# A change to a kernel

A Trainium2 kernel in raw Bass. Each change is traced through the code before it is run; then its result is given, and at the end why.

## The inputs

From the reference program:

~~~python
D_MODEL = 1024
BATCH = 1
SEQ = 1024
DEPTH = 2
DEC_BATCH = 8
DEC_SEQ = 4
PAST_LEN = 2048
PAGE_SIZE = 128
RET_HEADS = 4
RET_QK_DIM = D_MODEL // RET_HEADS
RET_V_DIM = 2 * RET_QK_DIM
RET_CHUNK = 128
SWA_HEAD_DIM = 64
SWA_Q_HEADS = D_MODEL // SWA_HEAD_DIM
SWA_KV_HEADS = 4
SWA_GROUP = SWA_Q_HEADS // SWA_KV_HEADS
WINDOW = 128
SWA_BLOCK = WINDOW
D_FF = 4 * D_MODEL
ROPE_THETA = 10000.0
EPS = 1e-6
NEG_INF = -1e30
N_RET = (DEPTH + 1) // 2
N_SWA = DEPTH // 2
kernel_name = "hybrid_retention_swa_sink_decoder_step"
_drawn_inputs = setup_inputs
def setup_inputs(seed: int = 0) -> dict:
    key = jax.random.key(seed)
    ks = jax.random.split(key, 16)
    f32 = jnp.float32
    nrm = lambda k, shape, scale: jax.random.normal(k, shape, f32) * scale
    L = min(WINDOW, PAST_LEN)
    ret_in = 2 * RET_HEADS * RET_QK_DIM + 2 * RET_HEADS * RET_V_DIM
    swa_in = (SWA_Q_HEADS + 2 * SWA_KV_HEADS) * SWA_HEAD_DIM
    return {
        "x_prompt": nrm(ks[0], (BATCH, SEQ, D_MODEL), 1.0),
        "x_sample": nrm(ks[1], (DEC_BATCH, DEC_SEQ, D_MODEL), 1.0),
        "state_ret": nrm(ks[2], (N_RET, DEC_BATCH, RET_HEADS, RET_QK_DIM, RET_V_DIM), 0.5),
        "cache_swa_k": nrm(ks[3], (N_SWA, DEC_BATCH, L, SWA_KV_HEADS, SWA_HEAD_DIM), 1.0),
        "cache_swa_v": nrm(ks[4], (N_SWA, DEC_BATCH, L, SWA_KV_HEADS, SWA_HEAD_DIM), 1.0),
        "norm_mix": 1.0 + nrm(ks[5], (DEPTH, D_MODEL), 0.1),
        "norm_ffn": 1.0 + nrm(ks[6], (DEPTH, D_MODEL), 0.1),
        "ret_w_in": nrm(ks[7], (N_RET, D_MODEL, ret_in), D_MODEL ** -0.5),
        "ret_w_out": nrm(ks[8], (N_RET, RET_HEADS * RET_V_DIM, D_MODEL), (RET_HEADS * RET_V_DIM) ** -0.5),
        "swa_w_qkv": nrm(ks[9], (N_SWA, D_MODEL, swa_in), D_MODEL ** -0.5),
        "swa_q_norm": 1.0 + nrm(ks[10], (N_SWA, SWA_HEAD_DIM), 0.1),
        "swa_k_norm": 1.0 + nrm(ks[11], (N_SWA, SWA_HEAD_DIM), 0.1),
        "swa_sinks": nrm(ks[12], (N_SWA, SWA_Q_HEADS), 1.0),
        "swa_w_o": nrm(ks[13], (N_SWA, SWA_Q_HEADS * SWA_HEAD_DIM, D_MODEL), (SWA_Q_HEADS * SWA_HEAD_DIM) ** -0.5),
        "ffn_w_up": nrm(ks[14], (DEPTH, D_MODEL, D_FF), D_MODEL ** -0.5),
        "ffn_w_down": nrm(ks[15], (DEPTH, D_FF, D_MODEL), D_FF ** -0.5),
    }
def setup_inputs(seed=0):
    import zlib
    import numpy as np
    out = dict(_drawn_inputs(seed))
    spreads = {}
    factors = {'swa_q_norm': 6.26, 'swa_sinks': 8.0}
    for name, (base, spread) in spreads.items():
        noise = np.random.default_rng([zlib.crc32(name.encode()), seed]).standard_normal(out[name].shape)
        drawn = base * np.exp(spread * noise) if base else spread * noise
        out[name] = __import__('jax').numpy.asarray(drawn.astype(out[name].dtype))
    for name, factor in factors.items():
        out[name] = (out[name] * factor).astype(out[name].dtype)
    return out
~~~

## The kernel

This version passes the check below. Parts that the changes do not touch are left out, as marked.

~~~python
import numpy as np
import concourse.bass as bass
from concourse import mybir
from contextlib import ExitStack
F32 = mybir.dt.float32
F32R = mybir.dt.float32r
ALU = mybir.AluOpType
ACT = mybir.ActivationFunctionType
AX = mybir.AxisListType
P = 128
D = 1024
SEQ = 1024
NB, NT = 8, 4
NS = NB * NT
TOK = SEQ + NS
TB, NTB = 352, 3
DT = D // P
RH, DK, DV = 4, 256, 512
CH = SEQ // P
PAST = 2048
WIN = 128
HD = 64
KVH = 4
NPAIR, GR = 2, 4
# ... lines 25 to 27 left out
NEG = -1e30
THETA = 10000.0
KG = 4
RING = 4
# ... lines 32 to 38 left out
N_SLABS = FFN1_SLAB + FFC * FFN_SLABS
RET_MT, FFN_MT, SWA_MT = 12 + DT, 4 + DT, 6 + DT
# ... lines 41 to 46 left out
C_ID, C_ONE, C_GAIN = 0, P, 2 * P
C_EPS = C_GAIN + 4 * DT
C_BM = C_EPS + 1
C_QN, C_KN, C_QX, C_KX = (C_BM + NB + i for i in range(4))
C_SINK = C_KX + 1
# ... lines 52 to 58 stand in the diff
    with ExitStack() as ctx:
        base = (nc.sbuf_base + 31) // 32 * 32
        def at(name, offset, shape, dt):
            return nc.alloc_sbuf_tensor_at(name, shape, dt, offset=base + offset)
        TT = TOK * 4
        o_x, o_hhi, o_hlo = 0, DT * TT, 2 * DT * TT
        o_ahi = 3 * DT * TT
# ... lines 66 to 71 left out
        o_work = (o_cst + 4 * C_N + 31) // 32 * 32
        x = at("x", o_x, [P, DT, TOK], F32)
        hhi = at("hhi", o_hhi, [P, DT, TOK], F32R)
        hlo = at("hlo", o_hlo, [P, DT, TOK], F32R)
# ... lines 76 to 80 left out
        rst = at("rst", o_rst, [P, TOK], F32)
        cst = at("cst", o_cst, [P, C_N], F32)
        ident = cst[:, C_ID:C_ID + P]
        ones = cst[:, C_ONE:C_ONE + P]
        eps = cst[:, C_EPS:C_EPS + 1]
# ... lines 86 to 92 left out
        o_r = o_v + (CH + 1) * DV * 4
        s_ret = at("s_ret", o_r, [P, 2, DV], F32)
        sc_t = at("sc_t", o_r + 4096, [P, 2, P], F32)
        k_tok = at("k_tok", o_r + 5120, [P, 2, DK], F32)
# ... lines 97 to 102 stand in the diff
        k4 = at("k4", o_r + 11072, [P, 2, 4, NS], F32)
        v4 = at("v4", o_ahi, [P, 4, 4, NS], F32)
        o_t = at("o_t", o_ahi, [P, 4, TOK], F32)
        tmp = at("tmp", o_alo, [P, 4, TOK], F32)
        s0 = at("s0", o_alo, [P, 4, 2, DV], F32)
        sq = at("sq", o_work, [P, 2, TOK], F32)
        ssum = at("ssum", o_work + 2 * TT, [P, TOK], F32)
        relu = at("relu", o_work + 4 * TT, [P, 2, TOK], F32)
        a2 = at("a2", o_work + 6 * TT, [P, 2, TOK], F32)
        q_a = at("q_a", o_work, [P, GR, TOK], F32)
        k_z = at("k_z", o_work + 4 * TT, [P, 2, TOK], F32)
        o_a = o_work + 6 * TT
        v_a = at("v_a", o_a, [P, CH + 1, P], F32)
        acst = at("acst", o_a + 4608, [P, A_N], F32)
        ast = at("ast", o_a + 4608 + 4 * A_N, [P, 96], F32)
        o_b = o_a + 4992 + 4 * A_N
        kc = at("kc", o_b, [P, NB, P], F32)
        vc = at("vc", o_b + 4096, [P, NB, P], F32)
        nk = at("nk", o_b + 8192, [P, 2, P], F32)
        vt_a = at("vt_a", o_b + 9216, [P, TOK], F32)
# ... lines 123 to 136 stand in the diff
        w_in = [sem(f"w_in{i}") for i in range(RING)]
        w_hi = sem("w_hi")
        w_lo = sem("w_lo")
        slab_used = sem("slab_used")
        mt_free = sem("mt_free")
# ... lines 142 to 144 left out
        h_hi = sem("h_hi")
# ... lines 146 to 154 stand in the diff
        dve_seq = sem("dve_seq")
# ... lines 156 to 180 left out
        ac_in = sem("ac_in")
# ... lines 182 to 191 stand in the diff
        nk_kept = sem("nk_kept")
# ... lines 193 to 195 left out
        kct_kept = sem("kct_kept")
# ... lines 197 to 220 left out
        def bank_set(m):
            return ps[:, 3 * (m % 2):3 * (m % 2) + NTB, 0:TB]
        def blocks(tile):
            return tile.rearrange("p (b t) -> p b t", b=NTB)
        HU = 2 * CH
        def turned(p, k):
# ... lines 227 to 232 stand in the diff
                for i in range(a, b):
# ... lines 234 to 281 left out
            sp.dma_start(acst[:, :], attn_consts).then_inc(ac_in, 16)
            for p in range(NPAIR):
# ... lines 284 to 287 left out
                feats = slice(2 * p * HD, (2 * p + 2) * HD)
                if p:
                    sp.wait_ge(os_done, p)
# ... lines 291 to 297 stand in the diff
                    sp.dma_start(vs_out[:, 0:WIN - NT, :], cache_v[:, NT:WIN, :]).then_inc(swa_out, 16)
                slabs(quad, 15, 19)
                sp.wait_ge(av_kept, 3 * (p + 1))
                sp.dma_start(vp_out[:, feats], v_a[:, CH - 1, :]).then_inc(swa_out, 16)
# ... lines 302 to 304 left out
                sp.wait_ge(nk_kept, 4 * (p + 1))
                sp.dma_start(kp_out[:, feats], nk[:, 0, :]).then_inc(swa_out, 16)
# ... lines 307 to 316 left out
            sp.wait_ge(swa_out, 16 * (2 + NPAIR * (2 + 2 * NB)))
# ... lines 318 to 321 left out
        def _(pool):
            def sum_squares(phase):
                for k in range(DT):
                    n = phase * DT + k
# ... lines 326 to 332 stand in the diff
                        pool.tensor_tensor(ssum[:, :], ssum[:, :], sq[:, k % 2, :], ALU.add).then_inc(sum_done, 1)
# ... lines 334 to 336 left out
            for p in range(NPAIR):
# ... lines 338 to 353 left out
        def _(act):
            def split(quad, a, b, last=N_SLABS):
                for i in range(a + LEAD, b + LEAD):
                    if isinstance(quad, int) and 4 * quad + i >= last:
                        continue
                    act.wait_ge(w_in[i % RING], 16 * (quad + i // RING + 1))
                    if not (isinstance(quad, int) and 4 * quad + i < RING):
                        act.wait_ge(slab_used, quad * 4 + (i - RING + 1))
                    act.copy(whi[:, i % RING, :], wraw[:, i % RING, :]).then_inc(w_hi, 1)
            def gain_x(k, phase):
                g = C_GAIN + phase * DT + k
                act.mul(hhi[:, k, :], x[:, k, :], cst[:, g:g + 1]).then_inc(h_hi, 1)
                n = phase * DT + k
# ... lines 367 to 378 stand in the diff
                act.wait_ge(x_in[k], 16)
                gain_x(k, 0)
            def keep_v(h, e):
                for half in range(2):
                    act.wait_ge(v_turned, h * 9 + (2 * e + half + 1))
                    act.copy(v_tok[:, 4 * half:4 * half + 4, e * P:(e + 1) * P],
                             ps[:, 6 + half, :].rearrange("p (c f) -> p c f", c=4)).then_inc(v_kept, 1)
# ... lines 386 to 390 left out
            def norm_o(h, c):
# ... lines 392 to 406 left out
                act.mul(o_tok[0:rows, :], ps[0:rows, bank, :], stat[0:rows, 3:4]).then_inc(o_kept, 1)
            def ret_head(h, first, last):
                quad = h * (RET_SLABS // 4)
# ... lines 410 to 416 stand in the diff
                    if e:
# ... lines 418 to 420 left out
                act.copy(v_smp[:, :], ps[:, 4, :]).then_inc(v_kept, 1)
# ... lines 422 to 439 left out
            def ffn(c, slab0, mt0, a0, up0, phase, next_phase):
                quad = c * (FFN_SLABS // 4) + slab0 // 4
                for m in range(4):
# ... lines 443 to 449 stand in the diff
                    act.wait_ge(a2_done, up + 1)
                    act.copy(ahi[:, m, :], a2[:, m % 2, :]).then_inc(a_hi, 1)
                for m in range(DT):
                    split(quad, 8 + m, 9 + m)
                    if next_phase is not None:
                        act.wait_ge(mt_free, c * FFN_MT + (mt0 + 4 + m + 1))
                        gain_x(m, next_phase)
            def mlp(slab0, mt0, a0, up0, phase, next_phase):
                ffn(0, slab0, mt0, a0, up0, phase, None)
                with act.Fori(1, FFC - 1) as c:
# ... lines 460 to 472 stand in the diff
                    for a, b in ((0, HD // 2), (HD // 2, 0)):
                        act.dma_start(zr[half + a:half + a + HD // 2, m % 2, :],
                                      z_a[half + b:half + b + HD // 2, m % 2, :]).then_inc(zr_in[m % 2], 16)
                act.activation(zz[:, :], z_a[:, m % 2, :], ACT.Square).then_inc(zz_done, 1)
            def exponentials(u, k):
                slot, lo = u % 4, P if k < 2 else 0
                st = 32 + 16 * slot
                act.wait_ge(m_ready, u + 1)
                for j in range(GR):
                    act.activation(p_a[:, slot, j, lo:], p_a[:, slot, j, lo:], ACT.Exp,
                                   bias=ast[:, st + j:st + j + 1], accum_out=ast[:, st + 4 + j:st + 5 + j]
                                   ).then_inc(p_done, 1)
                act.activation(ast[:, st + 8:st + 12], ast[:, st + 8:st + 12], ACT.Exp).then_inc(p_done, 1)
            def keep_out(u, k):
# ... lines 487 to 489 left out
                act.copy(q_a[rows, :, c * P:(c + 1) * P],
                         ps[rows, 6 + k % 2, :].rearrange("p (r t) -> p r t", r=GR)).then_inc(out_kept, 1)
            def pair(p):
# ... lines 493 to 512 stand in the diff
                    act.wait_ge(swa_out, 16 * (2 + p * (2 + 2 * NB)))
# ... lines 514 to 533 stand in the diff
                        keep_out(u - 2, k - 2)
                    if k + 1 < HU:
                        exponentials(u + 1, k + 1)
# ... lines 537 to 539 left out
                    act.copy(pt_a[:, u % 2, 1, :], ps[:, 5, :]).then_inc(pt1_kept, 1)
# ... lines 541 to 561 left out
        def _(dve):
            def split(quad, a, b, last=N_SLABS):
                for i in range(a + LEAD, b + LEAD):
                    if isinstance(quad, int) and 4 * quad + i >= last:
                        continue
                    dve.wait_ge(w_hi, quad * 4 + (i + 1))
                    dve.tensor_tensor(wlo[:, i % RING, :], wraw[:, i % RING, :], f32(whi[:, i % RING, :]),
                                      ALU.subtract).then_inc(w_lo, 1)
            def gain_x(k, phase):
                g = C_GAIN + phase * DT + k
# ... lines 572 to 581 stand in the diff
            def add_x(k, m, slab_end):
                dve.wait_ge(slab_used, slab_end)
                dve.tensor_tensor(blocks(x[:, k, :]), bank_set(m), blocks(x[:, k, :]), ALU.add).then_inc(mt_free, 1)
            split(0, -LEAD, 0)
            for k in range(DT):
                gain_x(k, 0)
            N_SEQ = 12 + (CH + 1) + 1 + 3 + 2
# ... lines 589 to 762 left out
            total = [RH * N_SEQ]
            def chain(ins):
                total[0] += 1
# ... lines 766 to 791 stand in the diff
                st = 32 + 16 * slot
                dve.wait_ge(s_done, u + 1)
                if k >= 4:
                    dve.wait_ge(pt_done, turned(p, k - 3))
                scores = ps[:, 2 * (k % 2):2 * (k % 2) + 2, :].rearrange("p b (j n) -> p (b j) n", j=2)
                mask = acst[:, A_MASK + lo:A_MASK + 2 * P].unsqueeze(1).to_broadcast([P, GR, 2 * P - lo])
                dve.scalar_tensor_tensor(out=p_a[:, slot, :, lo:], in0=scores[:, :, lo:], scalar=HD ** -0.5,
                                         in1=mask, op0=ALU.mult, op1=ALU.add).then_inc(s_kept, 1)
                dve.wait_ge(s_kept, u + 1)
                sink = cst[:, C_SINK + PH * p + GR * (k % 2):C_SINK + PH * p + GR * (k % 2) + GR]
                chain(dve.tensor_reduce(ast[:, st + 12:st + 16], p_a[:, slot, :, lo:], AX.X, ALU.max))
                chain(dve.tensor_tensor(ast[:, st + 4:st + 8], ast[:, st + 12:st + 16], sink, ALU.max))
                chain(dve.tensor_scalar(ast[:, st:st + 4], ast[:, st + 4:st + 8], -1.0, None, ALU.mult))
                dve.tensor_tensor(ast[:, st + 8:st + 12], ast[:, st:st + 4], sink, ALU.add).then_inc(m_ready, 1)
            def denominators(p, k):
                u = p * HU + k
                st = 32 + 16 * (u % 4)
                dve.wait_ge(p_done, 5 * (u + 1))
                chain(dve.tensor_tensor(ast[:, st + 4:st + 8], ast[:, st + 4:st + 8], ast[:, st + 8:st + 12], ALU.add))
# ... lines 811 to 817 stand in the diff
                                    q_a[part, :, SEQ:TOK].rearrange("p r (b t) -> p r b t", b=NB)
                                    ).then_inc(qbd_ready, 1)
                dve.wait_ge(sm_in, 16 * (p + 1))
# ... lines 821 to 827 stand in the diff
                dve.wait_ge(sas_kept, 3 * (p + 1))
                sink = cst[0:NS, C_SINKS + p:C_SINKS + p + 1]
                chain(dve.tensor_reduce(ast[0:NS, 0:8], sa[0:NS, :, :], AX.X, ALU.max))
                chain(dve.tensor_scalar(ast[0:NS, 8:16], ast[0:NS, 0:8], sink, -1.0, ALU.max, ALU.mult))
# ... lines 832 to 839 left out
            def sample_out(p):
                dve.wait_ge(os_done, p + 1)
                for s in range(2):
                    part = slice(HD * s, HD * (s + 1))
                    view = ps[part, 7, 0:NB * NS].rearrange("p (b n) -> p b n", b=NB)[:, :, 16 * s:16 * s + 16]
                    dve.tensor_copy(q_a[part, :, SEQ:TOK].rearrange("p r (b t) -> p r b t", b=NB),
                                    view.rearrange("p b (r t) -> p r b t", r=GR)).then_inc(os_kept, 1)
# ... lines 847 to 872 stand in the diff
                        dve.tensor_copy(pt_a[:, u % 2, 0, :], ps[:, 4, :]).then_inc(pt0_kept, 1)
                    if k == 1:
                        sample_out(p)
                for r in range(GR):
                    dve.wait_ge(a_hi, SWA_A + 4 * p + r + 1)
                    dve.tensor_tensor(alo[:, r, :], q_a[:, r, :], f32(ahi[:, r, :]), ALU.subtract).then_inc(a_lo, 1)
# ... lines 879 to 890 left out
        def _(pe):
# ... lines 892 to 899 left out
            def product(m, mt, quad, i0, n_slabs, hi, lo, k_ready=None, between=None):
                for s in range(n_slabs):
                    i = i0 + s
                    pe.wait_ge(w_lo, quad * 4 + (i + 1))
                    if s == 0 and not (isinstance(mt, int) and mt < 2):
                        pe.wait_ge(mt_free, mt - 1)
                    for k in range(KG):
                        if k_ready is not None:
                            pe.wait_ge(k_ready[0], k_ready[1] + (s * KG + k + 1))
                        mm = passes(m, i % RING, s, k, hi, lo, s == 0 and k == 0, s == n_slabs - 1 and k == KG - 1)
                    mm.then_inc(slab_used, 1)
                    if between is not None:
                        between(s)
            def products(m, mt, quad, i0, a0):
                for j in range(2):
                    pe.wait_ge(w_lo, quad * 4 + (i0 + j + 1))
                    pe.wait_ge(mt_free, mt + (j - 1))
# ... lines 917 to 921 left out
                for j in range(2):
# ... lines 923 to 936 stand in the diff
                    if e:
                        pe.wait_ge(v_kept, h * 9 + (2 * e + half - 1))
                    for c in range(4):
                        t = (4 * half + c) * P
                        mm = pe.transpose(ps[:, 6 + half, c * P:(c + 1) * P], tmp[:, e, t:t + P], ident)
                    mm.then_inc(v_turned, 1)
            def scores(h, c):
                i = h * (CH + 1) + c
                rows = NS if c == CH else P
                tok = slice(c * P, c * P + rows)
# ... lines 947 to 994 left out
            def sample_heads(h):
# ... lines 996 to 999 left out
                for b in range(NB):
# ... lines 1001 to 1004 left out
                    bank = 6 * (b % 2)
# ... lines 1006 to 1009 left out
                    for j in range(2):
                        mm = pe.matmul(ps[:, bank + j, :], k_sel[:, b, j * P:(j + 1) * P], v_smp[:, :],
                                       start=True, stop=True)
                    mm.then_inc(sts_done, 1)
# ... lines 1014 to 1016 left out
            def ret_head(h, first):
# ... lines 1018 to 1026 stand in the diff
                turn_v(h, 3)
                pe.wait_ge(four_ready, 2 * (h + 1))
                for e in range(4):
                    mm = pe.transpose(ps[:, 4, e * P:(e + 1) * P], v4[:, e, :, :].rearrange("p r t -> p (r t)"), ident)
                mm.then_inc(v_turned, 1)
# ... lines 1032 to 1046 left out
            def ffn(c, slab0, mt0, a0, phase):
                quad = c * (FFN_SLABS // 4) + slab0 // 4
# ... lines 1049 to 1075 stand in the diff
                for half in range(2):
                    for b in range(4):
                        mm = pe.transpose(ps[:, 6 + half, b * P:(b + 1) * P], kc[:, 4 * half + b, :], ident)
                    mm.then_inc(kct_done, 1)
            def sample_scores(p):
                pe.wait_ge(qbd_ready, 2 * (p + 1))
# ... lines 1082 to 1090 stand in the diff
                pe.wait_ge(sa_ready, p + 1)
                for b in range(NB):
                    pe.transpose(ps[:, 7, b * NS:(b + 1) * NS], sa[0:NS, b, 0:P], ident[0:NS, 0:NS])
                for b in range(NB, 2 * NB):
                    mm = pe.transpose(ps[0:NS, 7, b * NS:(b + 1) * NS], sa[0:NS, b - NB, P:KEYS],
                                      ident[0:NS, 0:NS])
                mm.then_inc(pts_done, 1)
            def sample_out(p):
                pe.wait_ge(pts_kept, 2 * (p + 1))
                for b in range(NB):
                    out = ps[:, 7, b * NS:(b + 1) * NS]
                    pe.matmul(out, vc[:, b, :], pts[:, 0, b, :], start=True, stop=False)
                    mm = pe.matmul(out, v_a[0:NS, CH, :], pts[0:NS, 1, b, :], start=False, stop=True)
                mm.then_inc(os_done, 1)
            def block_scores(p, k):
                u, c, s = p * HU + k, k // 2, k % 2
                if k >= 2:
                    pe.wait_ge(s_kept, u - 1)
                lo = P if c == 0 else 0
                keys = slice((c - 1) * P + lo, (c + 1) * P)
                for r in range(GR):
                    col = (r % 2) * 2 * P
                    mm = pe.matmul(ps[:, 2 * s + r // 2, col + lo:col + 2 * P], q_a[:, r, c * P:(c + 1) * P],
                                   k_z[:, s, keys], start=True, stop=True)
                mm.then_inc(s_done, 1)
# ... lines 1116 to 1126 left out
            def block_out(p, k):
# ... lines 1128 to 1134 left out
                for t in range(0 if c else 1, 2):
                    mm = pe.matmul(ps[:, 6 + s, :], v_a[:, c - 1 + t, :], pt_a[:, u % 2, t, :],
                                   start=(t == 0 or c == 0), stop=(t == 1))
                mm.then_inc(pv_done, 1)
            def pair(p):
                n = SWA_SLAB + p * SWA_SLABS
                mt = SWA_MT0 + p * SWA_MT
# ... lines 1142 to 1176 stand in the diff
                    elif k == 1:
# ... lines 1178 to 1191 left out
    half = [np.arange(0, D // 2), np.arange(D // 2, D)]
# ... lines 1193 to 1215 left out
    half = width // 2
    inv = np.float32(THETA) ** (-np.arange(half, dtype=np.float32) / np.float32(half))
# ... lines 1218 to 1220 left out
def _constants():
# ... lines 1222 to 1229 left out
    scale = DK ** -0.5
# ... lines 1231 to 1237 left out
    cols[:, C_BM:C_BM + NB] = np.tile(seq, 4)[:, None] == np.arange(NB)
    masks = np.zeros((RH, P, P + NS), np.float32)
    for h in range(RH):
        masks[h, :, :P] = np.where(i[None, :] >= i[:, None], np.exp(-(i + 1.0) * lg[h])[:, None] * scale, 0.0)
# ... lines 1242 to 1250 stand in the diff
    s_mask[:, :, :WIN] = np.where((d >= 0) & (d < WIN), 0.0, NEG)[:, None, :]
    for b in range(NB):
        for j in range(NT):
            s_mask[tq >= j, b, WIN + NT * b + j] = 0.0
# ... lines 1255 to 1263 left out
    cols, masks, decays, attn, s_mask, tables, attn_tables = _constants()
    gains = [inputs["norm_mix"][0], inputs["norm_ffn"][0], inputs["norm_mix"][1], inputs["norm_ffn"][1]]
    for phase, g in enumerate(gains):
# ... lines 1267 to 1302 left out
~~~

## The check

Each version is built for the chip and then run in the instruction-level simulator with its race detector on. The run must end, and the outputs must be finite and agree with the reference within bounds. A version can fail by a data race, a semaphore race, a deadlock, NaN or inf, wrong values, a read of memory that it has not written, or a refusal by the build. The simulator fills memory that was never written with NaN and refuses most reads of bytes that still belong to an earlier tile. The race detector takes semaphore waits and drains, with what follows from them, as order. Queue order serves between TensorE's matmuls and transposes, except in the row-tile case below; on another engine it does not order a compute instruction's write after an earlier compute instruction's read, whatever the distance. It also counts as data races, when nothing orders them, two engines on one PSUM bank and 32-partition quadrant, reads included; two matmuls from different row tiles of one tiling mode into one bank and quadrant; and two Pool instructions in which different Q7 cores both read or both write the same 16 partitions, the cores being counted from each operand's start partition. A wait on an engine's compute instruction covers its earlier compute instructions. Most reads of SBUF or PSUM bytes last written under another tensor's name are refused, padding included.

## Change 1, to the kernel above

~~~diff
--- before.py
+++ after.py
@@ -52,7 +52,7 @@
 C_SINKS = C_SINK + NPAIR * PH
 C_N = C_SINKS + NPAIR
 H_QDEC, H_KDEC, H_CDEC, H_QDS, H_KDS, H_CDS = range(6)
-A_BO, A_MASK, A_N = 0, P, P + 2 * P
+A_MASK, A_SEL, A_N = 0, 2 * P, 2 * P + 8
 KEYS = WIN + NS
 def trunk(nc, xT, weights, tables, attn_tables, consts, ret_masks, ret_decays, attn_consts, sample_mask,
           state_in, cache_k, cache_v, yT, state_p, kp_out, vp_out, state_s, ks_out, vs_out):
@@ -97,6 +97,8 @@
         o_tok = at("o_tok", o_r + 7168, [P, DV], F32)
         hmask = at("hmask", o_r + 9216, [P, P + NS], F32)
         stat = at("stat", o_r + 9856, [P, 4], F32)
+        inv = at("inv", o_r + 12096, [P, 2, 18], F32)
+        wide = at("wide", o_work + 6 * TT, [P, 18, HD], F32)
         hc = at("hc", o_r + 9888, [P, 6], F32)
         k_smp = at("k_smp", o_r + 9920, [P, DK], F32R)
         sc_smp = at("sc_smp", o_r + 10944, [P, NS], F32R)
@@ -123,14 +125,13 @@
         z_a = at("z_a", o_ahi, [P, 2, TOK], F32)
         zz = at("zz", o_ahi + 2 * TT, [P, TOK], F32)
         zr = at("zr", o_ahi + 3 * TT, [P, 2, TOK], F32)
-        nr = at("nr", o_ahi + 5 * TT, [P, TOK], F32)
         atab = at("atab", o_ahi + 6 * TT, [P, 2, TOK], F32)
         p_a = at("p_a", o_ahi, [P, 4, GR, 2 * P], F32)
         pt_a = at("pt_a", o_ahi + 16384, [P, 2, 2, GR * P], F32)
         sa = at("sa", o_ahi + 24576, [P, NB, KEYS], F32)
         q_bd = at("q_bd", o_ahi + 29696, [P, NB, NS], F32)
         pts = at("pts", o_ahi + 30720, [P, 2, NB, NS], F32)
-        bones = acst[:, A_BO:A_BO + P]
+        head_sel = acst[:, A_SEL:A_SEL + 2]
         ps = ctx.enter_context(nc.psum_tensor("ps", [P, 8, 512], F32))
         def sem(name):
             return ctx.enter_context(nc.semaphore(name))
@@ -146,9 +147,13 @@
         h_lo = sem("h_lo")
         sq_done = sem("sq_done")
         sum_done = sem("sum_done")
-        ssq_done = sem("ssq_done")
-        rst_sq = sem("rst_sq")
+        msum_done = sem("msum_done")
+        root_done = sem("root_done")
+        inv_done = sem("inv_done")
+        wide_done = sem("wide_done")
+        spread_done = sem("spread_done")
         rst_done = sem("rst_done")
+        zq_done = sem("zq_done")
         a2_done = sem("a2_done")
         a_hi = sem("a_hi")
         a_lo = sem("a_lo")
@@ -182,10 +187,7 @@
         zz_done = sem("zz_done")
         zr_in = [sem(f"zr_in{i}") for i in range(2)]
         zs_done = sem("zs_done")
-        hsum_done = sem("hsum_done")
-        hroot_done = sem("hroot_done")
         kz_zero = sem("kz_zero")
-        qk_ready = sem("qk_ready")
         av_turned = sem("av_turned")
         av_kept = sem("av_kept")
         nk_done = sem("nk_done")
@@ -227,6 +229,16 @@
             return p * (2 * HU - 2) + (k if k < 2 else 2 * k - 2)
         def f32(ap):
             return ap.bitcast(F32)
+        PARTS = ((6, slice(0, SEQ // 2)), (7, slice(SEQ // 2, SEQ)), (6, slice(SEQ, TOK)))
+        def norm_use(phase):
+            return phase if phase < 3 else phase + 5 * NPAIR
+        def tile_use(p, m):
+            return 3 + 5 * p + m
+        def wide_part(part):
+            bank, tok = PARTS[part]
+            return ps[:, bank, P - NS:P] if part == 2 else ps[:, bank, :]
+        def kept_before(p):
+            return 18 * p
         @block.sync
         def _(sp):
             def slabs(quad, a, b):
@@ -291,7 +303,7 @@
                 sp.dma_start(kc[:, :, :], cache_k[:, :, feats].rearrange("b k f -> k b f")).then_inc(kc_in, 16)
                 sp.dma_start(vc[:, :, :], cache_v[:, :, feats].rearrange("b k f -> k b f")).then_inc(kc_in, 16)
                 slabs(quad, 4, 15)
-                sp.wait_ge(qk_ready, 6 * (p + 1))
+                sp.wait_ge(zq_done, kept_before(p + 1))
                 sp.dma_start(sa[0:NS, :, :], sample_mask).then_inc(sm_in, 16)
                 if p == 0:
                     sp.dma_start(ks_out[:, 0:WIN - NT, :], cache_k[:, NT:WIN, :]).then_inc(swa_out, 16)
@@ -326,7 +338,7 @@
                     pool.wait_ge(sq_done, n + 1)
                     if k == 0:
                         if phase:
-                            pool.wait_ge(ssq_done, phase)
+                            pool.wait_ge(msum_done, norm_use(phase - 1) + 1)
                         pool.tensor_copy(ssum[:, :], sq[:, 0, :]).then_inc(sum_done, 1)
                     else:
                         pool.wait_ge(sum_done, n)
@@ -367,12 +379,10 @@
                 if n >= 2:
                     act.wait_ge(sum_done, n - 1)
                 act.activation(sq[:, k % 2, :], x[:, k, :], ACT.Square).then_inc(sq_done, 1)
-            def norm(phase):
-                act.wait_ge(ssq_done, phase + 1)
-                if phase:
-                    act.wait_ge(rst_done, phase)
-                act.activation(blocks(rst[:, :]), ps[:, 3:6, 0:TB], ACT.Sqrt, bias=eps, scale=1.0 / D
-                               ).then_inc(rst_sq, 1)
+            def roots(i, width):
+                act.wait_ge(msum_done, i + 1)
+                act.activation(inv[:, 0, :], ps[:, 7, 0:18], ACT.Sqrt, bias=eps, scale=1.0 / width
+                               ).then_inc(root_done, 1)
             split(0, -LEAD, 0)
             act.wait_ge(c_in, 16)
             for k in range(DT):
@@ -410,7 +420,7 @@
                 mt = h * RET_MT
                 split(quad, 0, 2)
                 if first:
-                    norm(0)
+                    roots(norm_use(0), D)
                 split(quad, 2, 8)
                 for e in range(4):
                     split(quad, 8 + 2 * e, 10 + 2 * e)
@@ -443,7 +453,7 @@
                     up = c * 4 + (up0 + m)
                     split(quad, 2 * m, 2 * m + 2)
                     if m == 0 and phase is not None:
-                        norm(phase)
+                        roots(norm_use(phase), D)
                     act.wait_ge(mt_free, c * FFN_MT + (mt0 + m + 1))
                     act.wait_ge(a_lo, c * 4 + (a0 + m - 1))
                     act.activation(a2[:, m % 2, :], relu[:, m % 2, :], ACT.Square).then_inc(a2_done, 1)
@@ -460,13 +470,6 @@
                     ffn(c, slab0, mt0, a0, up0, None, None)
                 ffn(FFC - 1, slab0, mt0, a0, up0, None, next_phase)
             mlp(FFN0_SLAB, FFN0_MT, FFN0_A, 0, 1, 2)
-            def head_roots(p, m, t):
-                i = 5 * p + m
-                act.wait_ge(hsum_done, 3 * i + t + 1)
-                if t == 0 and i:
-                    act.wait_ge(qk_ready, 6 * p + m if m else 6 * p)
-                act.activation(nr[:, t * TB:(t + 1) * TB], ps[:, 6 + t % 2, 0:TB], ACT.Sqrt, bias=eps,
-                               scale=1.0 / HD).then_inc(hroot_done, 1)
             def square_head(p, m):
                 act.wait_ge(mt_free, SWA_MT0 + p * SWA_MT + m + 1)
                 for half in range(0, P, HD):
@@ -493,20 +496,20 @@
                 quad = (SWA_SLAB + p * SWA_SLABS) // 4
                 for m in range(6):
                     split(quad, 2 * m, 2 * m + 1)
+                    if m > 1:
+                        roots(tile_use(p, m - 1), HD)
+                    elif m == 1 and p:
+                        roots(tile_use(p, 0), HD)
+                    split(quad, 2 * m + 1, 2 * m + 2)
                     if m == 0:
-                        split(quad, 1, 2)
-                        if p == 0:
-                            norm(2)
-                    else:
-                        head_roots(p, m - 1, 0)
-                        head_roots(p, m - 1, 1)
-                        split(quad, 2 * m + 1, 2 * m + 2)
-                        head_roots(p, m - 1, 2)
-                    if m == 1:
                         for half in range(2):
                             act.wait_ge(kct_done, 2 * p + half + 1)
                             act.copy(kc[:, 4 * half:4 * half + 4, :],
                                      ps[:, 6 + half, :].rearrange("p (b f) -> p b f", b=4)).then_inc(kct_kept, 1)
+                        if p == 0:
+                            roots(norm_use(2), D)
+                    elif m == 1 and p == 0:
+                        roots(tile_use(0, 0), HD)
                     if m < 5:
                         square_head(p, m)
                 if p:
@@ -514,20 +517,20 @@
                 for half in range(2):
                     act.wait_ge(av_turned, 3 * p + half + 1)
                     act.copy(v_a[:, 4 * half:4 * half + 4, :],
-                             ps[:, 6 + half, :].rearrange("p (c f) -> p c f", c=4)).then_inc(av_kept, 1)
+                             ps[:, half, :].rearrange("p (c f) -> p c f", c=4)).then_inc(av_kept, 1)
                 act.wait_ge(av_turned, 3 * p + 3)
-                act.copy(v_a[0:NS, CH, :], ps[0:NS, 4, 0:P]).then_inc(av_kept, 1)
+                act.copy(v_a[0:NS, CH, :], ps[0:NS, 2, 0:P]).then_inc(av_kept, 1)
                 act.wait_ge(nk_done, p + 1)
                 for s in range(2):
                     col, f = s * P + s * HD, slice(s * HD, (s + 1) * HD)
-                    act.copy(nk[:, 0, f], ps[:, 5, col:col + HD]).then_inc(nk_kept, 1)
-                    act.copy(nk[0:NS, 1, f], ps[0:NS, 5, 2 * P + col:2 * P + col + HD]).then_inc(nk_kept, 1)
+                    act.copy(nk[:, 0, f], ps[:, 3, col:col + HD]).then_inc(nk_kept, 1)
+                    act.copy(nk[0:NS, 1, f], ps[0:NS, 3, 2 * P + col:2 * P + col + HD]).then_inc(nk_kept, 1)
+                exponentials(p * HU, 0)
                 act.wait_ge(sa_max, p + 1)
                 for b in range(NB):
                     act.activation(sa[0:NS, b, :], sa[0:NS, b, :], ACT.Exp, bias=ast[0:NS, 8 + b:9 + b],
                                    accum_out=ast[0:NS, 16 + b:17 + b]).then_inc(sa_exp, 1)
                 act.activation(ast[0:NS, 24:32], ast[0:NS, 24:32], ACT.Exp).then_inc(sa_exp, 1)
-                exponentials(p * HU, 0)
                 for k in range(HU):
                     u = p * HU + k
                     if k >= 2:
@@ -572,10 +575,21 @@
                 dve.wait_ge(h_hi, phase * DT + k + 1)
                 dve.scalar_tensor_tensor(out=hlo[:, k, :], in0=x[:, k, :], scalar=cst[:, g:g + 1],
                                          in1=f32(hhi[:, k, :]), op0=ALU.mult, op1=ALU.subtract).then_inc(h_lo, 1)
+            def inverses(i):
+                dve.wait_ge(root_done, i + 1)
+                dve.reciprocal(inv[:, 1, :], inv[:, 0, :]).then_inc(inv_done, 1)
+                if i:
+                    dve.wait_ge(spread_done, 3 * i)
+                dve.wait_ge(inv_done, i + 1)
+                dve.tensor_copy(wide[:, :, :], inv[:, 1, :].unsqueeze(2).to_broadcast([P, 18, HD])
+                                ).then_inc(wide_done, 1)
             def norm(phase):
-                dve.wait_ge(rst_sq, phase + 1)
-                dve.reciprocal(rst[:, :], rst[:, :]).then_inc(rst_done, 1)
-                dve.wait_ge(rst_done, phase + 1)
+                i = norm_use(phase)
+                inverses(i)
+                for part, (bank, tok) in enumerate(PARTS):
+                    dve.wait_ge(spread_done, 3 * i + part + 1)
+                    dve.tensor_copy(rst[:, tok], wide_part(part)).then_inc(rst_done, 1)
+                dve.wait_ge(rst_done, 3 * (phase + 1))
             def read_normed(m, slab_end, out):
                 dve.wait_ge(slab_used, slab_end)
                 dve.tensor_tensor(blocks(out), bank_set(m), blocks(rst[:, :]), ALU.mult).then_inc(mt_free, 1)
@@ -766,26 +780,27 @@
                 ins.then_inc(dve_seq, 1)
                 dve.wait_ge(dve_seq, total[0])
             def rope_head(p, m):
-                i = 5 * p + m
                 z = z_a[:, m % 2, :]
                 gain, gain_x = (C_QN, C_QX) if m < GR else (C_KN, C_KX)
-                dve.wait_ge(hroot_done, 3 * i + 3)
-                dve.reciprocal(nr[:, :], nr[:, :]).then_inc(dve_seq, 1)
-                total[0] += 1
-                dve.wait_ge(zz_done, i + 1)
-                dve.wait_ge(zs_done, i + 1)
+                dve.wait_ge(zz_done, 5 * p + m + 1)
+                dve.wait_ge(zs_done, 5 * p + m + 1)
                 if m == 0:
                     dve.wait_ge(tab_in, 48 * RH + 16 * (p + 1))
                 chain(dve.scalar_tensor_tensor(out=z, in0=z, scalar=cst[:, gain:gain + 1], in1=atab[:, 0, :],
                                                op0=ALU.mult, op1=ALU.mult))
                 chain(dve.scalar_tensor_tensor(out=z, in0=zr[:, m % 2, :], scalar=cst[:, gain_x:gain_x + 1], in1=z,
                                                op0=ALU.mult, op1=ALU.add))
+            def finish_head(p, m, part):
+                tok = PARTS[part][1]
+                dve.wait_ge(spread_done, 3 * tile_use(p, m) + part + 1)
                 if m < GR:
-                    dve.tensor_tensor(q_a[:, m, :], z, nr[:, :], ALU.mult).then_inc(qk_ready, 1)
+                    dve.tensor_tensor(q_a[:, m, tok], z_a[:, m % 2, tok], wide_part(part), ALU.mult
+                                      ).then_inc(zq_done, 1)
                 else:
                     for s in range(2):
-                        part = slice(HD * s, HD * (s + 1))
-                        dve.tensor_tensor(k_z[part, s, :], z[part, :], nr[part, :], ALU.mult).then_inc(qk_ready, 1)
+                        half = slice(HD * s, HD * (s + 1))
+                        dve.tensor_tensor(k_z[half, s, tok], z_a[half, m % 2, tok], wide_part(part)[half], ALU.mult
+                                          ).then_inc(zq_done, 1)
             def scale_scores(p, k):
                 u = p * HU + k
                 slot, lo = u % 4, P if k < 2 else 0
@@ -811,7 +826,7 @@
                 dve.reciprocal(ast[:, st + 12:st + 16], ast[:, st + 4:st + 8]).then_inc(den_ready, 1)
             def sample_scores(p):
                 chain(dve.memset(q_bd[:, :, :], 0.0))
-                dve.wait_ge(qk_ready, 6 * p + 4)
+                dve.wait_ge(zq_done, kept_before(p) + 3 * GR)
                 for s in range(2):
                     part = slice(HD * s, HD * (s + 1))
                     dve.tensor_copy(q_bd[part, :, 16 * s:16 * s + 16].rearrange("p b (r t) -> p r b t", r=GR),
@@ -821,7 +836,7 @@
                 dve.wait_ge(sas_done, p + 1)
                 for k in range(3):
                     nb = min(3, NB - 3 * k)
-                    view = ps[0:NS, k, 0:nb * KEYS].rearrange("p (b n) -> p b n", b=nb)
+                    view = ps[0:NS, 4 + k, 0:nb * KEYS].rearrange("p (b n) -> p b n", b=nb)
                     dve.scalar_tensor_tensor(out=sa[0:NS, 3 * k:3 * k + nb, :], in0=view, scalar=HD ** -0.5,
                                              in1=sa[0:NS, 3 * k:3 * k + nb, :], op0=ALU.mult, op1=ALU.add
                                              ).then_inc(sas_kept, 1)
@@ -847,26 +862,43 @@
             def pair(p):
                 n = SWA_SLAB + p * SWA_SLABS
                 quad = n // 4
+                if p == 0:
+                    for s in range(2):
+                        dve.memset(k_z[HD * (1 - s):HD * (2 - s), s, :], 0.0).then_inc(kz_zero, 1)
                 for m in range(6):
-                    split(quad, 2 * m, 2 * m + 2)
-                    if p == 0 and m == 0:
+                    split(quad, 2 * m, 2 * m + 1)
+                    early = p or m > 1
+                    if m == 2 and p == 0:
+                        for part in range(3):
+                            finish_head(0, 0, part)
+                    if m and early:
+                        inverses(tile_use(p, m - 1))
+                    split(quad, 2 * m + 1, 2 * m + 2)
+                    if m == 0 and p == 0:
                         norm(2)
-                        for s in range(2):
-                            dve.memset(k_z[HD * (1 - s):HD * (2 - s), s, :], 0.0).then_inc(kz_zero, 1)
+                    if m > 2 or m == 2 and p:
+                        finish_head(p, m - 2, 2)
+                    if m and early:
+                        rope_head(p, m - 1)
                     read_normed(m, n + 2 * m + 2, z_a[:, m % 2, :] if m < 5 else vt_a[:, :])
-                    if m:
-                        rope_head(p, m - 1)
+                    if m and early:
+                        finish_head(p, m - 1, 0)
+                        finish_head(p, m - 1, 1)
+                    elif m:
+                        inverses(tile_use(0, 0))
+                        rope_head(0, 0)
+                finish_head(p, 4, 2)
+                scale_scores(p, 0)
                 sample_scores(p)
-                scale_scores(p, 0)
+                scale_scores(p, 1)
                 sample_probs(p)
-                scale_scores(p, 1)
                 denominators(p, 0)
                 for k in range(HU):
                     u = p * HU + k
+                    if k + 2 < HU:
+                        scale_scores(p, k + 2)
                     if k + 1 < HU:
                         denominators(p, k + 1)
-                    if k + 2 < HU:
-                        scale_scores(p, k + 2)
                     if k >= 2:
                         dve.wait_ge(pt_done, turned(p, k) + 1)
                         dve.wait_ge(pv_done, u - 1)
@@ -923,14 +955,26 @@
                     passes(m + j, (i0 + j) % RING, 0, KG - 1, ahi, alo, False, True).then_inc(slab_used, 1)
                 for j in range(2, DT):
                     product(m + j, mt + j, quad, i0 + j, 1, ahi, alo)
-            def norm(phase, mt):
-                pe.wait_ge(sum_done, (phase + 1) * DT)
-                if phase:
-                    pe.wait_ge(mt_free, mt - 1)
-                for t in range(NTB):
-                    mm = pe.matmul(ps[:, 3 + t, 0:TB], ones, ssum[:, t * TB:(t + 1) * TB], start=True, stop=True)
-                mm.then_inc(ssq_done, 1)
-                pe.wait_ge(rst_sq, phase + 1)
+            def mean_squares(i, squares, select):
+                for c in range(CH + 1):
+                    t = min(c * P, TOK - P)
+                    mm = pe.matmul(ps[:, 7, 2 * c:2 * c + 2], squares[:, t:t + P], select, start=True, stop=True)
+                mm.then_inc(msum_done, 1)
+            def spread(i, part):
+                pe.wait_ge(wide_done, i + 1)
+                for c in ((0, 1, 2, 3), (4, 5, 6, 7), (8,))[part]:
+                    mm = pe.transpose(ps[:, PARTS[part][0], c % 4 * P:(c % 4 + 1) * P],
+                                      wide[:, 2 * c:2 * c + 2, :].rearrange("p s f -> p (s f)"), ident)
+                mm.then_inc(spread_done, 1)
+            def norm(phase, step):
+                if step < 0:
+                    pe.wait_ge(sum_done, (phase + 1) * DT)
+                    mean_squares(norm_use(phase), ssum, ones[:, 0:2])
+                elif step == 0:
+                    spread(norm_use(phase), 0)
+                    spread(norm_use(phase), 1)
+                    pe.wait_ge(rst_done, 3 * phase + 1)
+                    spread(norm_use(phase), 2)
             def turn_v(h, e):
                 pe.wait_ge(mt_free, h * RET_MT + (4 + e + 1))
                 for half in range(2):
@@ -1018,9 +1062,10 @@
                 quad = h * (RET_SLABS // 4)
                 mt = h * RET_MT
                 for m in range(8):
-                    product(m, mt + m, quad, 2 * m, 2, hhi, hlo, (h_lo, 0) if first and m == 0 else None)
+                    product(m, mt + m, quad, 2 * m, 2, hhi, hlo, (h_lo, 0) if first and m == 0 else None,
+                            (lambda step: norm(0, step)) if first and m == 1 else None)
                     if first and m == 0:
-                        norm(0, 0)
+                        norm(0, -1)
                     if m > 4:
                         turn_v(h, m - 5)
                 pe.wait_ge(mt_free, mt + 8)
@@ -1049,27 +1094,47 @@
                 mt = c * FFN_MT + mt0
                 for m in range(4):
                     first = m == 0 and phase is not None
-                    product(m, mt + m, quad, 2 * m, 2, hhi, hlo, (h_lo, phase * DT) if first else None)
+                    product(m, mt + m, quad, 2 * m, 2, hhi, hlo, (h_lo, phase * DT) if first else None,
+                            (lambda step: norm(phase, step)) if phase is not None and m == 1 else None)
                     if first:
-                        norm(phase, mt + 1)
+                        norm(phase, -1)
                 products(4, mt + 4, quad, 8, c * 4 + a0)
             def mlp(slab0, mt0, a0, phase):
                 ffn(0, slab0, mt0, a0, phase)
                 with pe.Fori(1, FFC) as c:
                     ffn(c, slab0, mt0, a0, None)
             mlp(FFN0_SLAB, FFN0_MT, FFN0_A, 1)
-            def head_sums(p, m):
-                i = 5 * p + m
-                def between(s):
-                    pe.wait_ge(zz_done, i + 1)
-                    for t in ((0, 1), (2,))[s]:
-                        if t == 2:
-                            pe.wait_ge(hroot_done, 3 * i + 1)
-                        elif t == 0 and m:
-                            pe.wait_ge(hroot_done, 3 * i)
-                            pe.wait_ge(kct_kept, 2 * (p + 1))
-                        pe.matmul(ps[:, 6 + t % 2, 0:TB], bones, zz[:, t * TB:(t + 1) * TB], start=True, stop=True
-                                  ).then_inc(hsum_done, 1)
+            def tile_squares(p, m):
+                if m == 0 and p == 0:
+                    pe.wait_ge(rst_done, 9)
+                elif m == 0:
+                    pe.wait_ge(kct_kept, 2 * (p + 1))
+                pe.wait_ge(zz_done, 5 * p + m + 1)
+                mean_squares(tile_use(p, m), zz, head_sel)
+            def spread_tile(p, m, part):
+                if part == 0 and m:
+                    pe.wait_ge(zq_done, kept_before(p) + 3 * m)
+                elif part == 2:
+                    pe.wait_ge(zq_done, kept_before(p) + (3 * m + 1 if m < GR else 3 * m + 2))
+                spread(tile_use(p, m), part)
+            def heads_rms(p, m):
+                def between(step):
+                    if step == 0:
+                        if m == 1 and p == 0:
+                            norm(2, 0)
+                            return
+                        if m == 2 and p == 0:
+                            spread_tile(p, 0, 0)
+                            spread_tile(p, 0, 1)
+                        if m > 1:
+                            spread_tile(p, m - 2, 2)
+                            pe.wait_ge(zq_done, kept_before(p) + 3 * (m - 2) + 2)
+                        tile_squares(p, m - 1)
+                    elif m == 1 and p == 0:
+                        tile_squares(p, 0)
+                    else:
+                        spread_tile(p, m - 1, 0)
+                        spread_tile(p, m - 1, 1)
                 return between
             def turn_cache(p):
                 pe.wait_ge(kc_in, 32 * (p + 1))
@@ -1082,9 +1147,9 @@
                 pe.wait_ge(kct_kept, 2 * (p + 1))
                 for b in range(NB):
                     col = (b % 3) * KEYS
-                    pe.matmul(ps[0:NS, b // 3, col:col + P], q_bd[:, b, :], kc[:, b, :], start=True, stop=True)
+                    pe.matmul(ps[0:NS, 4 + b // 3, col:col + P], q_bd[:, b, :], kc[:, b, :], start=True, stop=True)
                     for s in range(2):
-                        mm = pe.matmul(ps[0:NS, b // 3, col + P:col + KEYS], q_bd[:, b, :], k_z[:, s, SEQ:TOK],
+                        mm = pe.matmul(ps[0:NS, 4 + b // 3, col + P:col + KEYS], q_bd[:, b, :], k_z[:, s, SEQ:TOK],
                                        start=(s == 0), stop=(s == 1))
                 mm.then_inc(sas_done, 1)
             def sample_turn(p):
@@ -1142,35 +1207,34 @@
                 for m in range(6):
                     first = p == 0 and m == 0
                     product(m, mt + m, n // 4, 2 * m, 2, hhi, hlo, (h_lo, 2 * DT) if first else None,
-                            head_sums(p, m - 1) if m else None)
-                    if first:
-                        norm(2, mt + 1)
-                    if m == 1:
-                        pe.wait_ge(hroot_done, 15 * p + 3)
+                            heads_rms(p, m) if m else None)
+                    if m == 0:
                         turn_cache(p)
+                        if first:
+                            pe.wait_ge(kct_kept, 2)
+                            norm(2, -1)
                 pe.wait_ge(mt_free, mt + 6)
-                pe.wait_ge(hroot_done, 15 * (p + 1))
                 for half in range(2):
                     for c in range(4):
                         t = (4 * half + c) * P
-                        mm = pe.transpose(ps[:, 6 + half, c * P:(c + 1) * P], vt_a[:, t:t + P], ident)
+                        mm = pe.transpose(ps[:, half, c * P:(c + 1) * P], vt_a[:, t:t + P], ident)
                     mm.then_inc(av_turned, 1)
-                pe.transpose(ps[0:NS, 4, 0:P], vt_a[:, SEQ:TOK], ident).then_inc(av_turned, 1)
-                pe.wait_ge(qk_ready, 6 * (p + 1))
+                pe.transpose(ps[0:NS, 2, 0:P], vt_a[:, SEQ:TOK], ident).then_inc(av_turned, 1)
+                spread_tile(p, 4, 2)
+                pe.wait_ge(av_kept, 3 * (p + 1))
+                pe.wait_ge(zq_done, kept_before(p + 1))
+                block_scores(p, 0)
                 for s in range(2):
-                    pe.transpose(ps[:, 5, s * P:(s + 1) * P], k_z[:, s, SEQ - P:SEQ], ident)
-                    mm = pe.transpose(ps[0:NS, 5, (2 + s) * P:(3 + s) * P], k_z[:, s, SEQ:TOK], ident)
+                    pe.transpose(ps[:, 3, s * P:(s + 1) * P], k_z[:, s, SEQ - P:SEQ], ident)
+                    mm = pe.transpose(ps[0:NS, 3, (2 + s) * P:(3 + s) * P], k_z[:, s, SEQ:TOK], ident)
                 mm.then_inc(nk_done, 1)
                 sample_scores(p)
+                pe.wait_ge(nk_kept, 4 * (p + 1))
+                block_scores(p, 1)
                 pe.wait_ge(sas_kept, 3 * (p + 1))
-                block_scores(p, 0)
-                block_scores(p, 1)
                 for k in range(HU):
                     if k + 2 < HU:
                         block_scores(p, k + 2)
-                    if k == 0:
-                        pe.wait_ge(nk_kept, 4 * (p + 1))
-                        pe.wait_ge(av_kept, 3 * (p + 1))
                     turn_probs(p, k)
                     if k == 0:
                         sample_turn(p)
@@ -1242,9 +1306,9 @@
         own = (seq[:, None] == seq[None, :]) & (t[None, :] >= t[:, None])
         masks[h, :, P:] = np.tile(np.where(own, np.exp(-(t + 1.0) * lg[h])[:, None] * scale, 0.0), (4, 1))
     attn = np.zeros((P, A_N), np.float32)
-    attn[:, A_BO:A_BO + P] = (i[:, None] // HD) == (i[None, :] // HD)
+    attn[:, A_SEL:A_SEL + 2] = (i[:, None] // HD) == np.arange(2)
     d = i[:, None] + P - np.arange(2 * P)[None, :]
-    attn[:, A_MASK:] = np.where((d >= 0) & (d < WIN), 0.0, NEG)
+    attn[:, A_MASK:A_MASK + 2 * P] = np.where((d >= 0) & (d < WIN), 0.0, NEG)
     tq = np.arange(NS) % NT
     s_mask = np.full((NS, NB, KEYS), NEG, np.float32)
     d = tq[:, None] + WIN - np.arange(WIN)[None, :]
~~~

### Trace

1. Hunks in order.
 - Constants: `A_SEL` replaces `A_BO`; `A_N` goes from 384 to 264.
 - Tiles: `inv` at `o_r + 12096`, `wide` at `o_work + 6 * TT`. `nr` and `bones` go; `head_sel` arrives.
 - Semaphores: `msum_done`, `root_done`, `inv_done`, `wide_done`, `spread_done`, `zq_done` replace `ssq_done`, `rst_sq`, `hsum_done`, `hroot_done`, `qk_ready`.
 - Helpers: `PARTS` (banks 6, 7, 6), `norm_use`, `tile_use`, `wide_part`, `kept_before`.
 - SP: waits on `zq_done`. Pool: waits on `msum_done`.
 - ACT: `roots`; V copies from banks 0 to 2, `nk` from bank 3; `exponentials(p * HU, 0)` moved earlier.
 - DVE: `inverses`, `norm`, `finish_head`; sample scores read banks 4 to 6; `pair` reordered.
 - PE: `mean_squares`, `spread`, `norm`, `heads_rms`; `pair` reordered, banks moved.
 - Host: selector columns.

2. Norm numbering. `norm_use` gives 0, 1, 2 and, for phase 3, 13. `tile_use` gives 3..7 for pair 0 and 8..12 for pair 1. The sequence has no gap, so a wait of `i + 1` on `msum_done`, `root_done` and `wide_done` names one event. `spread_done` gets three per use, matching `3 * i`.

3. `zq_done` counts. Tiles 0 to 3 give three each, tile 4 gives two per part, six in all: 12 + 6 = 18 = `kept_before(1)`. `spread_tile(p, 4, 2)` waits for 18p + 14, which is 12 plus four half-writes of parts 0 and 1. For m = 3, 3m + 1 = 10 is part 0 of tile 3. These agree.

4. Chunk geometry. For c = 8, `t = min(1024, 928)` = 928, so tokens 1024..1055 sit at rows 96..127. `wide_part(2)` reads columns 96..127 of bank 6, and chunk 8 is transposed to columns 0..127. This closes. `wide[:, 2c:2c+2, :]` repeats column 2c over 64 entries and 2c+1 over 64, matching the two heads; with `ones[:, 0:2]` both are the full sum.

5. PSUM bank 7. `mean_squares` writes columns 0..17, ACT reads them, then `spread(i, 1)` overwrites. The latter waits `wide_done`, which follows `root_done`. The next `mean_squares` needs DVE to have finished part 1 of the tile before: `pe.wait_ge(zq_done, kept_before(p) + 3 * (m - 2) + 2)`. For m = 5 that is 11: tiles 0 to 2 plus parts 0 and 1 of tile 3. Closed. For bank 6, part 2 waits for part 0 to be read (`rst_done` 3·phase + 1, or the `3 * m + 1` form).

6. `inv` reuse. Could ACT's next `roots` overwrite `inv[:, 0, :]` while the reciprocal reads it? The next `msum_done` is issued after `spread`, which waited `wide_done`; DVE issues that after waiting on `inv_done`. Closed. `inv` starts where `k4` (1024 bytes at 11072) ends, at 12096. The upper limit of that region is left out.

7. `wide` against its neighbours. Its size is 18 * 64 * 4 = 4608 bytes at `o_work + 6 * TT`. `v_a` is at `o_a = o_work + 6 * TT` with 9 * 512 = 4608 bytes. They are the same bytes. `a2` starts there too. `acst` begins at 4608, clear of it. Against `a2` in the FFN: ACT writes `a2` after `mt_free`, which follows DVE's `norm`, which waited for all three spreads. That closes for printed lines.

8. Question: does ACT write `v_a` only after PE has finished with `wide`? PE at the tail of `pair`:
 `pe.transpose(ps[0:NS, 2, 0:P], vt_a[:, SEQ:TOK], ident).then_inc(av_turned, 1)`
 `spread_tile(p, 4, 2)`
 The second reads `wide[:, 16:18, :]`, bytes 16 * 256 = 4096 to 4608, all partitions. ACT:
 `act.wait_ge(av_turned, 3 * p + 3)`
 `act.copy(v_a[0:NS, CH, :], ps[0:NS, 2, 0:P]).then_inc(av_kept, 1)`
 The copy writes bytes 8 * 512 = 4096 to 4608 of partitions 0..31. These bytes coincide.

9. Is there an order? `av_turned` at 3 is raised by the PE instruction ahead of the spread, so ACT's wait says nothing of the spread. For p = 0 ACT's earlier waits include `roots(tile_use(0, 3))`, `square_head(0, 4)` and `av_turned`; tile 4's own `roots` call must precede its spread. In the ACT loop `roots(tile_use(p, m - 1))` at m = 5 covers tile 4, before `wide` for tile 4 is even written. So ACT has no wait on `spread_done` 24 (use 7, part 2), nor on `zq_done` after it.
 In the other direction, the spread waits `wide_done` and `zq_done` 14, both DVE events that do not depend on the ACT copy. `pe.wait_ge(av_kept, ...)` stands after the spread. Nothing orders the two.

10. The first copies: `v_a[:, 0:4, :]` and `v_a[:, 4:8, :]` cover chunks 0 to 7, read by `spread_tile(p, 4, 0)` and part 1. PE issued those in `product(5)` step 1, ahead of the `av_turned` transposes, so `av_turned` covers them. Only chunk 8 is exposed.

11. Timing of the exposed pair. The spread waits for four DVE multiplies after `read_normed(5)`, and ACT for nine transposes and two 512-column copies after the same event. Either may come first. If ACT lands first, PE would also read bytes last written under `v_a`. Both accesses are unordered whichever wins.

12. A second place: pair 1. DVE's `inverses(tile_use(1, 0))` writes `wide` at m = 1, while pair 0's `sp.dma_start(vp_out[:, feats], v_a[:, CH - 1, :])` reads those bytes. The printed guard, `act.wait_ge(swa_out, 16 * (2 + p * (2 + 2 * NB)))`, sits after ACT's m loop, too late for that write. SP's lines 284 to 287 are left out, so this one is likely rather than settled. It would come later anyway.

13. Remaining places. `nk` in bank 3, V in banks 0 to 2 and sample scores in banks 4 to 6 are guarded by `mt_free`, `zq_done`, `av_kept`, `nk_kept` and `sas_kept`. `block_scores(p, 0)` writes banks 0 and 1 after `av_kept`; `block_scores(p, 1)` writes 2 and 3 after `nk_kept`. ACT's early `exponentials(p * HU, 0)` needs `m_ready`, which DVE gives through `scale_scores(p, 0)` before `sample_scores`. No cycle appears.

14. Weighing. The first fault is in pair 0: PE's read of `wide` chunk 8 and ACT's write of `v_a` chunk 8 share bytes with no semaphore between them. It holds on every schedule as a data race. The forecast is a data race.

Verdict before the run: it fails with a data race (chance of passing: 4 in 100).

### Result

The version failed with a data race.

~~~text
RaceCondition: Single-core race (core 0)
READ(wide_72) without proper synchronization with prior op WRITE(v_a_87) which is Activation instruction #633, but this READ is only synchronized with Activation instructions through #630.
Prior Instruction I-2279 : ACT TensorCopy wait:S[av_turned]>=3 out=[dt.float32@v_a_87_set+1024:[[1152, 32], [1, 128]]] in=[dt.float32@ps_set+1024:[[4096, 32], [1, 128]]]  update:S[av_kept]++1
Current Instruction I-10997 :  PE Matmult wait:S[wide_done]>=8 out=[dt.float32@ps_set+3072:[[4096, 128], [1, 128]]] in=[dt.float32@cst_58_set:[[319, 128], [1, 128]], dt.float32@wide_72_set+1024:[[1152, 128], [1, 128]]] start_tensor_calc=True stop_tensor_calc=True is_transpose=True tile_size=(128, 128) tile_position=(0, 0)  update:S[spread_done]++1
~~~

## Trying a fix

Steps 8 and 9 found it: PE's read of `wide_72` (I-10997, `wide_done` 8) has no order with ACT's `v_a_87` copy (I-2279, `av_turned` 3). The chunk 8 spread must precede that signal. Step 12's unguarded SP reads need `swa_out` before `wide` is rewritten, for phase 3 also.

~~~diff
--- before.py
+++ after.py
@@ -581,4 +581,6 @@
                 if i:
                     dve.wait_ge(spread_done, 3 * i)
+                if i in (tile_use(1, 0), norm_use(3)):
+                    dve.wait_ge(swa_out, 16 * (2 + (i - 3) // 5 * (2 + 2 * NB)))
                 dve.wait_ge(inv_done, i + 1)
                 dve.tensor_copy(wide[:, :, :], inv[:, 1, :].unsqueeze(2).to_broadcast([P, 18, HD])
@@ -1220,6 +1222,6 @@
                         mm = pe.transpose(ps[:, half, c * P:(c + 1) * P], vt_a[:, t:t + P], ident)
                     mm.then_inc(av_turned, 1)
+                spread_tile(p, 4, 2)
                 pe.transpose(ps[0:NS, 2, 0:P], vt_a[:, SEQ:TOK], ident).then_inc(av_turned, 1)
-                spread_tile(p, 4, 2)
                 pe.wait_ge(av_kept, 3 * (p + 1))
                 pe.wait_ge(zq_done, kept_before(p + 1))
~~~

The third `av_turned` now covers the last spread, whose own waits need only DVE writes that do not depend on the V copy. Before uses 8 and 13 DVE waits for 320 and 608 on `swa_out`, so the earlier pair's stores have read `v_a`. The risk is left-out SP order, which could make these waits hang, or another race that the first one hid. A pass is more likely. Chance of passing: 79 in 100.

The patched version passed the check.

The run confirms that the patched version has no race the check can see; it was not run on a chip. The swap cures the fault. The last V transpose now stands behind the spread's wait on `zq_done`, so it can no longer run while DVE's part 0 multiplies are still pending. "The chunk 8 spread must precede that signal" is stricter than needed: a wait by ACT on the spread's own `spread_done` before the copy would order the two as well. "Step 12's unguarded SP reads" guesses at left-out SP lines: only printed guards are known to come late. The `swa_out` waits are not proven needed and hold DVE for stores.

## Why change 1 failed

The rule comes from the check's text: a wait on an engine's compute instruction covers its earlier compute instructions; it does not cover those after it. The Trainium skill's tensor-engine page adds that matmuls complete in program order. Before the change `v_a` was not shared with a tile of the norm.

By the code a chip would likely get right numbers (not run). ACT changes rows 0 to 31 only; transposed, those are columns 0 to 31 of bank 6, while `wide_part(2)` reads columns 96 to 127. Old and new values are finite.

The trace in hindsight. The forecast of the trace reached the real cause, and steps 8 and 9, which decide it, hold. Step 3 is false where it explains 14 as "12 plus four half-writes of parts 0 and 1": `3 * m + 2` for m = 4 is 12 plus the two half-writes of part 0, the part that used bank 6. Step 11 is false in the same way: after `read_normed(5)` the spread waits for two DVE multiplies, not four. Neither changes the verdict.

Step 12's "likely rather than settled" rests on left-out SP lines. The failing run stopped before that place, and the patched version adds waits there, so neither run shows a second race, and it should not be counted as found. Step 13's absence of a cycle fits the passing run.

To carry over. When a change places a new tile over bytes that another tile takes later, check chunk by chunk that the later write is ordered, directly or through other waits, after the last read of the new tile.
